# Issuing queue and semaphore of the last projection section's store, and the order of the SSM output matmuls

A Trainium2 kernel in raw Bass, reviewed for correctness before it was run.

## The reference

~~~python
import math
import jax, jax.numpy as jnp
from jax import lax
import numpy as np
D_MODEL = 1024
BATCH = 1
SEQ = 512
DEPTH = 1
HEAD_DIM = 64
HEADS_PER_GROUP = D_MODEL // 2 // HEAD_DIM
ATTN_PATTERN = ((128, 1), (512, 4), (2048, 16))
N_ATTN_GROUPS = len(ATTN_PATTERN)
ATTN_WIDTH = HEADS_PER_GROUP * HEAD_DIM
QKV_GROUP_WIDTH = N_ATTN_GROUPS * ATTN_WIDTH
BLK = 128
SSM_WIDTH = D_MODEL // 2
SSM_GROUP = 16
SSM_GROUPS = SSM_WIDTH // SSM_GROUP
SSM_STATE = 64
DT_MIN = 1e-3
DT_MAX = 1e-1
D_FF = ((8 * D_MODEL + 3 * 256 - 1) // (3 * 256)) * 256
EPS = 1e-6
IN_COLS = 3 * QKV_GROUP_WIDTH + SSM_WIDTH + 2 * D_MODEL
SPLIT_POINTS = (QKV_GROUP_WIDTH, 2 * QKV_GROUP_WIDTH, 3 * QKV_GROUP_WIDTH,
                3 * QKV_GROUP_WIDTH + SSM_WIDTH, 3 * QKV_GROUP_WIDTH + SSM_WIDTH + D_MODEL)
kernel_name = "hybrid_gated_dilated_attn_s5_swiglu"
def rms_norm(t, gain):
    t32 = t.astype(jnp.float32)
    y = t32 * lax.rsqrt(jnp.mean(t32 * t32, axis=-1, keepdims=True) + EPS) * gain.astype(jnp.float32)
    return y.astype(t.dtype)
def head_rms_norm(t, gain):
    t32 = t.astype(jnp.float32)
    return t32 * lax.rsqrt(jnp.mean(t32 * t32, axis=-1, keepdims=True) + EPS) * gain.astype(jnp.float32)
def dilated_window_attention(q, k, v, window, dilation):
    b_, L, H, E = q.shape
    span = window // dilation
    unit = dilation * BLK
    Lp = -(-L // unit) * unit
    M = Lp // dilation
    nb = M // BLK
    def to_blocks(t):
        t = jnp.pad(t, ((0, 0), (0, Lp - L), (0, 0), (0, 0)))
        t = t.reshape(b_, M, dilation, H, E).transpose(0, 2, 3, 1, 4)
        return t.reshape(b_, dilation, H, nb, BLK, E)
    def with_prev(t):
        prev = jnp.pad(t[:, :, :, :-1], ((0, 0), (0, 0), (0, 0), (1, 0), (0, 0), (0, 0)))
        return jnp.concatenate([prev, t], axis=4)
    qb = to_blocks(q)
    kw = with_prev(to_blocks(k))
    vw = with_prev(to_blocks(v))
    s = jnp.einsum('brhnqe,brhnke->brhnqk', qb, kw) * (HEAD_DIM ** -0.5)
    qi = jnp.arange(BLK)[:, None]
    ki = jnp.arange(2 * BLK)[None, :]
    dist = BLK + qi - ki
    blk = jnp.arange(nb)[:, None, None]
    mask = (dist >= 0) & (dist <= span) & (blk * BLK + ki - BLK >= 0)
    s = jnp.where(mask, s, -jnp.inf)
    m = jnp.max(s, axis=-1, keepdims=True)
    p = jnp.exp(s - m)
    denom = jnp.sum(p, axis=-1, keepdims=True)
    o = jnp.einsum('brhnqk,brhnke->brhnqe', p, vw) / denom
    lse = (m + jnp.log(denom))[..., 0]
    o = o.reshape(b_, dilation, H, M, E).transpose(0, 3, 1, 2, 4).reshape(b_, Lp, H, E)[:, :L]
    lse = lse.reshape(b_, dilation, H, M).transpose(0, 3, 1, 2).reshape(b_, Lp, H)[:, :L]
    return o, lse
def dilated_attention(q, k, v, g_q, g_k):
    b_, L, _ = q.shape
    shape = (b_, L, N_ATTN_GROUPS, HEADS_PER_GROUP, HEAD_DIM)
    q = head_rms_norm(q.reshape(shape), g_q)
    k = head_rms_norm(k.reshape(shape), g_k)
    v = v.reshape(shape).astype(jnp.float32)
    outs, lses = [], []
    for gi, (window, dilation) in enumerate(ATTN_PATTERN):
        o, lse = dilated_window_attention(q[:, :, gi], k[:, :, gi], v[:, :, gi], window, dilation)
        outs.append(o)
        lses.append(lse)
    w = jax.nn.softmax(jnp.stack(lses, axis=0), axis=0)
    out = jnp.sum(w[..., None] * jnp.stack(outs, axis=0), axis=0)
    return out.reshape(b_, L, ATTN_WIDTH)
def _complex_linear_combine(e1, e2):
    a1r, a1i, b1r, b1i = e1
    a2r, a2i, b2r, b2i = e2
    ar = a2r * a1r - a2i * a1i
    ai = a2r * a1i + a2i * a1r
    br = a2r * b1r - a2i * b1i + b2r
    bi = a2r * b1i + a2i * b1r + b2i
    return (ar, ai, br, bi)
def s5_ssm(u, lam_re, lam_im, log_dt, b_re, b_im, c_re, c_im, d_skip):
    b_, L, _ = u.shape
    u = u.astype(jnp.float32)
    lr = lam_re.astype(jnp.float32)
    li = lam_im.astype(jnp.float32)
    dt = jnp.exp(log_dt.astype(jnp.float32))[:, None]
    mag = jnp.exp(lr * dt)
    ang = li * dt
    abar_re = mag * jnp.cos(ang)
    abar_im = mag * jnp.sin(ang)
    nr = abar_re - 1.0
    ni = abar_im
    den = lr * lr + li * li
    cr = ((nr * lr + ni * li) / den)[..., None]
    ci = ((ni * lr - nr * li) / den)[..., None]
    br = b_re.astype(jnp.float32)
    bi = b_im.astype(jnp.float32)
    bbar_re = cr * br - ci * bi
    bbar_im = cr * bi + ci * br
    ug = u.reshape(b_, L, SSM_GROUPS, SSM_GROUP)
    bu_re = jnp.einsum('blgc,gpc->lbgp', ug, bbar_re)
    bu_im = jnp.einsum('blgc,gpc->lbgp', ug, bbar_im)
    a_re = jnp.broadcast_to(abar_re[None, None], (L, 1, SSM_GROUPS, SSM_STATE))
    a_im = jnp.broadcast_to(abar_im[None, None], (L, 1, SSM_GROUPS, SSM_STATE))
    _, _, xr, xi = lax.associative_scan(_complex_linear_combine, (a_re, a_im, bu_re, bu_im), axis=0)
    y = (jnp.einsum('lbgp,gcp->blgc', xr, c_re.astype(jnp.float32))
         - jnp.einsum('lbgp,gcp->blgc', xi, c_im.astype(jnp.float32)))
    return y.reshape(b_, L, SSM_WIDTH) + d_skip.astype(jnp.float32) * u
def setup_inputs(seed: int = 0) -> dict:
    key = jax.random.key(seed)
    ks = jax.random.split(key, 24)
    f32 = jnp.float32
    def normal(k, shape, scale):
        return jax.random.normal(k, shape, f32) * scale
    n_idx = jnp.arange(SSM_STATE, dtype=f32)
    return {
        "x": normal(ks[0], (BATCH, SEQ, D_MODEL), 1.0),
        "g_mix": 1.0 + normal(ks[1], (DEPTH, D_MODEL), 0.02),
        "w_in": normal(ks[2], (DEPTH, D_MODEL, IN_COLS), D_MODEL ** -0.5),
        "g_q": 1.0 + normal(ks[3], (DEPTH, HEAD_DIM), 0.02),
        "g_k": 1.0 + normal(ks[4], (DEPTH, HEAD_DIM), 0.02),
        "w_attn_proj": normal(ks[5], (DEPTH, ATTN_WIDTH, D_MODEL), ATTN_WIDTH ** -0.5),
        "lambda_re": -0.5 + normal(ks[6], (DEPTH, SSM_GROUPS, SSM_STATE), 0.01),
        "lambda_im": math.pi * n_idx + normal(ks[7], (DEPTH, SSM_GROUPS, SSM_STATE), 0.01),
        "log_dt": jax.random.uniform(ks[8], (DEPTH, SSM_GROUPS), f32, math.log(DT_MIN), math.log(DT_MAX)),
        "b_re": normal(ks[9], (DEPTH, SSM_GROUPS, SSM_STATE, SSM_GROUP), (2 * SSM_GROUP) ** -0.5),
        "b_im": normal(ks[10], (DEPTH, SSM_GROUPS, SSM_STATE, SSM_GROUP), (2 * SSM_GROUP) ** -0.5),
        "c_re": normal(ks[11], (DEPTH, SSM_GROUPS, SSM_GROUP, SSM_STATE), (2 * SSM_STATE) ** -0.5),
        "c_im": normal(ks[12], (DEPTH, SSM_GROUPS, SSM_GROUP, SSM_STATE), (2 * SSM_STATE) ** -0.5),
        "d_skip": normal(ks[13], (DEPTH, SSM_WIDTH), 1.0),
        "w_glu_a": normal(ks[14], (DEPTH, SSM_WIDTH, D_MODEL), SSM_WIDTH ** -0.5),
        "w_glu_b": normal(ks[15], (DEPTH, SSM_WIDTH, D_MODEL), SSM_WIDTH ** -0.5),
        "w_out": normal(ks[16], (DEPTH, D_MODEL, D_MODEL), D_MODEL ** -0.5),
        "g_ffn": 1.0 + normal(ks[17], (DEPTH, D_MODEL), 0.02),
        "w_ffn_gate": normal(ks[18], (DEPTH, D_MODEL, D_FF), D_MODEL ** -0.5),
        "w_ffn_up": normal(ks[19], (DEPTH, D_MODEL, D_FF), D_MODEL ** -0.5),
        "w_ffn_down": normal(ks[20], (DEPTH, D_FF, D_MODEL), D_FF ** -0.5),
    }
def reference(x, g_mix, w_in, g_q, g_k, w_attn_proj, lambda_re, lambda_im, log_dt,
              b_re, b_im, c_re, c_im, d_skip, w_glu_a, w_glu_b, w_out,
              g_ffn, w_ffn_gate, w_ffn_up, w_ffn_down):
    for l in range(DEPTH):
        h = rms_norm(x, g_mix[l])
        z = h @ w_in[l]
        q, k, v, u, gate_a, gate_s = jnp.split(z, SPLIT_POINTS, axis=-1)
        a = dilated_attention(q, k, v, g_q[l], g_k[l]).astype(x.dtype)
        a_out = a @ w_attn_proj[l]
        y = s5_ssm(u, lambda_re[l], lambda_im[l], log_dt[l], b_re[l], b_im[l],
                   c_re[l], c_im[l], d_skip[l])
        y = jax.nn.gelu(y).astype(x.dtype)
        s_out = (y @ w_glu_a[l]) * jax.nn.sigmoid(y @ w_glu_b[l])
        mix = jax.nn.sigmoid(gate_a) * a_out + jax.nn.sigmoid(gate_s) * s_out
        x = x + mix @ w_out[l]
        h2 = rms_norm(x, g_ffn[l])
        x = x + (jax.nn.silu(h2 @ w_ffn_gate[l]) * (h2 @ w_ffn_up[l])) @ w_ffn_down[l]
    return x
_drawn_inputs = setup_inputs
def setup_inputs(seed=0):
    import zlib
    import numpy as np
    out = dict(_drawn_inputs(seed))
    spreads = {}
    factors = {'g_mix': 8.0,
     'g_q': 8.0,
     'g_k': 8.0,
     'lambda_re': 64.0,
     'lambda_im': 39.088,
     'log_dt': 39.408,
     'b_re': 55.128,
     'b_im': 56.256,
     'c_re': 55.448,
     'c_im': 55.392,
     'g_ffn': 3.942}
    for name, (base, spread) in spreads.items():
        noise = np.random.default_rng([zlib.crc32(name.encode()), seed]).standard_normal(out[name].shape)
        drawn = base * np.exp(spread * noise) if base else spread * noise
        out[name] = __import__('jax').numpy.asarray(drawn.astype(out[name].dtype))
    for name, factor in factors.items():
        out[name] = (out[name] * factor).astype(out[name].dtype)
    return out
~~~

## The kernel before

This version passed the check below.

Parts that the change does not touch are left out, as marked.

~~~python
from contextlib import ExitStack
import numpy as np
import concourse.bass as bass
from concourse import mybir
F32 = mybir.dt.float32
F32R = mybir.dt.float32r
ALU = mybir.AluOpType
ACT = mybir.ActivationFunctionType
AX_X = mybir.AxisListType.X
P = 128
SEQ = 512
DM = 1024
TB = SEQ // P
KT = DM // P
HD = 64
NPAIR = 4
AW = 512
FF = 2816
FT = FF // P
FB = FF // 256
EPS = 1e-6
NG = 32
NPR = NG // 2
CH = 16
CL = 8
NC = SEQ // CL
WRAW = 4
WSPL = 2
W_V0 = 0
W_U = W_V0 + 4
W_V1 = W_U + 4
W_QK = W_V1 + 4
W_V2 = W_QK + 24
W_GATE = W_V2 + 4
W_MIX = W_GATE + 16
W_OUT = W_MIX + 12
W_FFN = W_OUT + 8
W_DOWN = W_FFN + 4 * FB
W_END = W_DOWN + FT
TWO_PI = 6.283185307179586
# ... lines 41 to 43 left out
ROUND = 12582912.0
PI_BELOW = 3.1415925
NEG = -1.0e30
N_PARAMS = 3
PARAMS = 16 * N_PARAMS
SMALL = 3 + 2 * KT + CH + 4
def build(nc, t):
    with ExitStack() as ctx:
        sems = {}
        def sem(name):
            if name not in sems:
                sems[name] = ctx.enter_context(nc.semaphore(name))
            return sems[name]
        def sb(stack, name, shape, dt=F32):
            return stack.enter_context(nc.sbuf_tensor(name, shape, dt))
# ... lines 59 to 75 left out
        with nc.sbuf_tensor("early", [P, 34816], F32) as early:
# ... lines 77 to 81 left out
        x_in_f = cut(early, TB * DM)
        zs = cut(early, 2 * TB * AW).rearrange("p (b m c) -> p b m c", b=2, m=TB)
        spare = cut(early, 2 * 2 * P)
        bc_f = cut(early, 4 * NPR * CH)
        ctr_f = bc_f[:, 0:2 * NPR * CH]
        bnat = bc_f[:, 2 * NPR * CH:4 * NPR * CH].rearrange("p (r q c) -> p r q c", r=2, q=NPR)
        bb_f = cut(early, 2 * (NPR + 1) * CH)
        m8row_f = cut(early, NPR * NC)
        aB_f = cut(early, 2 * NPR * CL * CH)
        ca = cut(early, 2 * NPR * (CL + 1) * CH).rearrange("p (r q k c) -> p r q k c", r=2, q=NPR, k=CL + 1)
        toep_f = cut(early, NG * CL * CH)
        rot_f = cut(early, 2 * NPR * NC)
        uc_f = cut(early, NG * NC)
        kall_f = cut(early, 1024)
        dadd = cut(early, 4 * CH).rearrange("p (g c) -> p g c", g=4)
# ... lines 97 to 103 left out
        xt = x_in_f.rearrange("p (k t) -> p k t", k=KT)
        sq = zs.rearrange("p b m c -> p (b m c)")
        uT = x_in_f[:, 0:4 * SEQ].rearrange("p (m x) -> p m x", m=4)
        w1T = x_in_f.rearrange("p (r q x) -> p r q x", r=2, q=NPR)
# ... lines 108 to 115 left out
        bb2 = toep_f[:, 2560:2560 + 2 * NPR * 2 * CH].rearrange("p (r q h c) -> p r q h c", r=2, q=NPR, h=2)
        xst = x_in_f.rearrange("p (r q h c) -> p r q h c", r=2, q=NPR, h=2)
        turned = [aB_f[:, n * 1024:(n + 1) * 1024] for n in range(4)]
        ygelu = rot_f
# ... lines 120 to 137 left out
        V_AT, V_STEP = 3072, 12544
# ... lines 139 to 153 left out
        shares_nat = off(9984, 64)
        shares_flat = off(10048, P)
        sgb = off(13856, 2048).rearrange("p (m t) -> p m t", m=4)
        x1 = off(0, 4096).rearrange("p (k t) -> p k t", k=KT)
        x1_sq = off(4096, 4096).rearrange("p (k t) -> p k t", k=KT)
        s_raw = off(8192, FT * SEQ).rearrange("p (m t) -> p m t", m=FT)
        sg = off(19456, 1024).rearrange("p (m t) -> p m t", m=2)
        y_out = off(4096, 4096).rearrange("p (k t) -> p k t", k=KT)
        ps = ctx.enter_context(nc.psum_tensor("ps", [P, 8, 512], F32))
        z_d = nc.dram_tensor("z_d", (9, SEQ, AW), F32, kind="Internal").ap()
        u_d = nc.dram_tensor("u_d", (NG * CH, CL, NC), F32, kind="Internal").ap()
        k_d = nc.dram_tensor("k_d", (NG, CH, CL * CH), F32, kind="Internal").ap()
        y_d = nc.dram_tensor("y_d", (NG * CH, CL, NC), F32, kind="Internal").ap()
        o_d = nc.dram_tensor("o_d", (SEQ, 4 * NPAIR), F32, kind="Internal").ap()
        w_d = nc.dram_tensor("w_d", (2, 2 * NPAIR, SEQ), F32, kind="Internal").ap()
        raw_landed = [sem(f"raw_landed{s}") for s in range(WRAW)]
        w_hi_done, w_lo_done = sem("w_hi_done"), sem("w_lo_done")
        gemm_steps = sem("gemm_steps")
        act_evac, dve_evac = sem("act_evac"), sem("dve_evac")
        misc_act, misc_dve = sem("misc_act"), sem("misc_dve")
        params_in = sem("params_in")
        xt_loaded = [sem(f"xt_loaded{n}") for n in range(TB)]
        gains_in, ident_in = sem("gains_in"), sem("ident_in")
        sq_done, sq_sum, norm_sums, norm_eps, norm_done = (
            sem("sq_done"), sem("sq_sum"), sem("norm_sums"), sem("norm_eps"), sem("norm_done"))
        norm_spread = sem("norm_spread")
        z_root, z_newton = sem("z_root"), sem("z_newton")
        zt_k_in, yT_in = sem("zt_k_in"), sem("yT_in")
        act_tab, dve_tab, pool_tab = sem("act_tab"), sem("dve_tab"), sem("pool_tab")
        hT_hi_done, hT_lo_done = sem("hT_hi_done"), sem("hT_lo_done")
        h2_hi_done, h2_lo_done, x1_squared, x1_added, x1_sums, norm2_eps, norm2_done, norm2_spread = (
            sem("h2_hi_done"), sem("h2_lo_done"), sem("x1_squared"), sem("x1_added"), sem("x1_sums"), sem("norm2_eps"),
            sem("norm2_done"), sem("norm2_spread"))
        ffn_evac, silu_done = sem("ffn_evac"), sem("silu_done")
        u_stored, uc_loaded = sem("u_stored"), sem("uc_loaded")
        z_stored, z_sq, z_sum, z_scaled, z_step = sem("z_stored"), sem("z_sq"), sem("z_sum"), sem("z_scaled"), sem("z_step")
        w1_filled, kall_done, kall_out = sem("w1_filled"), sem("kall_done"), sem("kall_out")
        k_stored, toep_in, xst_zeroed = sem("k_stored"), sem("toep_in"), sem("xst_zeroed")
        s_done, scan_step, xst_done, y_done = sem("s_done"), sem("scan_step"), sem("xst_done"), sem("y_done")
        y_stored, yT_hi_done, yT_lo_done = sem("y_stored"), sem("yT_hi_done"), sem("yT_lo_done")
        zt_qk_in, zt_v_in = sem("zt_qk_in"), sem("zt_v_in")
        qk_turned, scores_done, prob_done, prob_turned, o_done = (
            sem("qk_turned"), sem("scores_done"), sem("prob_done"), sem("prob_turned"), sem("o_done"))
        stats_done, stats_out, stats_in = sem("stats_done"), sem("stats_out"), sem("stats_in")
        cmb_dve, cmb_act, shares_done, shares_turned, shares_flat_done, shares_stored, spread_used, a_done, aT_hi_done, aT_lo_done = (
            sem("cmb_dve"), sem("cmb_act"), sem("shares_done"), sem("shares_turned"), sem("shares_flat_done"), sem("shares_stored"),
            sem("spread_used"), sem("a_done"),
            sem("aT_hi_done"), sem("aT_lo_done"))
        shares_spread = [sem(f"shares_spread{i}") for i in range(NPAIR)]
        glu_done, mix_mul, mix_done, mix_hi_done, mix_lo_done = (
            sem("glu_done"), sem("mix_mul"), sem("mix_done"), sem("mix_hi_done"), sem("mix_lo_done"))
        x1_in = sem("x1_in")
        s_raw_done, s_hi_done, s_lo_done = sem("mid_done"), sem("mid_hi_done"), sem("mid_lo_done")
        down_done, out_done, out_stored = sem("down_done"), sem("out_done"), sem("out_stored")
        MA_C, MA_W1, MA_K, MA_Y = 1, 5, 6, 10
        MD_W1, MD_S = 4, 5
        MA_PAIR, MD_PAIR = 11, 15
        MA_ATT, MD_ATT = MA_Y + NPAIR * MA_PAIR, MD_S + NPAIR * MD_PAIR
        def ma_probT(u):
            return 3 + u + 1
        def md_scores(u):
            return 3 + u + 1 + max(0, (u - 2) // 2)
        def md_out(n):
            return 3 + min(8, 2 * n + 4) + n + 1
        AE_U, DE_U = 0, 4
        AE_Z, DE_Z = AE_U + 18, DE_U + 18
        AE_G, DE_G = AE_Z + 16, DE_Z + 16
        AE_GLU, DE_GLU = AE_G + 8, DE_G + 8
        DE_MIX = DE_GLU + 8
        DE_OUT = DE_MIX + 8
        def wait_apart(eng, *waits):
            values = [eng.to_reg(value) for _, value in waits]
            eng.wait_ge(params_in, PARAMS)
            for (s, _), value in zip(waits, values):
                eng.wait_ge(s, value)
        def store_z(eng, sec, par):
            eng.dma_start(z_d[bass.ds(sec, 1)].rearrange("s (m p) c -> p (s m) c", p=P),
                          zs[:, bass.ds(par, 1)].rearrange("p b m c -> p (b m) c")).then_inc(z_stored, 16)
        TAB = {}
        ctx.enter_context(nc.allow_non_contiguous_dma(reason="small parameters"))
# ... lines 234 to 239 left out
        def _(sp):
# ... lines 241 to 254 left out
            for j in range(4):
                load(W_U + j, j, in_cols(9))
            sp.wait_ge(act_evac, AE_U + 2)
            sp.wait_ge(dve_evac, 2)
            store_z(sp, 6, 0)
            for j in range(4):
                load(W_V1 + j, j, in_cols(7))
            sp.wait_ge(dve_evac, DE_U + 2)
            sp.dma_start(u_d.rearrange("(m p) j c -> p m (j c)", p=P), uT).then_inc(u_stored, 16)
            load(W_QK, 0, in_cols(0))
            sp.wait_ge(u_stored, 16)
            ug = u_d.rearrange("(g h) j c -> h g j c", h=CH)
            for j in range(CL):
                sp.dma_start(uc[(CL - 1 - j) * CH:(CL - j) * CH], ug[:, :, j, :]).then_inc(uc_loaded, 16)
            for j in range(1, 4):
                load(W_QK + j, j, in_cols(0))
            sp.wait_ge(act_evac, AE_U + 4)
            sp.wait_ge(dve_evac, DE_U + 4)
            store_z(sp, 7, 1)
            with sp.Fori(1, 6) as c:
                for j in range(4):
                    load(W_QK + 4 * c + j, j, in_cols(c))
            for j in range(4):
                load(W_V2 + j, j, in_cols(8))
            for j in range(4):
                load(W_GATE + j, j, in_cols(10))
            def load_rows(sec, dst, i, done):
                src = z_d[sec][:, bass.ds(i * P, P)]
                if sec % 3 == 0:
                    sp.dma_start(dst.rearrange("p (n c) -> p n c", n=TB), src.rearrange("(n p) c -> p n c", p=P)
                                 ).then_inc(done, 16)
                else:
                    v = src.rearrange("(m a b) c -> a m b c", a=4, b=4)
                    for b in range(4):
                        sp.dma_start(dst[:, b * P:(b + 1) * P], v[:, :, b]).then_inc(done, 16)
            def load_pair(i, sections):
                for s in sections:
                    load_rows(s, off(s * 512, 512), i, zt_qk_in if s < 4 else zt_k_in)
            def load_values(i):
                for g in range(3):
                    load_rows(6 + g, late[:, bass.ds((i % 2) * V_STEP + (V_AT + g * 512), 512)], i, zt_v_in)
            sp.wait_ge(z_stored, 16 * 7)
            load_pair(0, range(4))
            sp.wait_ge(z_stored, 16 * 8)
            load_pair(0, (4, 5))
            sp.wait_ge(act_evac, AE_Z)
            sp.wait_ge(dve_evac, DE_Z)
            store_z(sp, 8, 0)
            sp.wait_ge(z_stored, 16 * 9)
            load_values(0)
            sp.wait_ge(y_stored, 16 * CL)
            with sp.Fori(1, NPAIR) as i:
                load(W_GATE + 4 * i, 0, in_cols(i + 10))
                sp.wait_ge(qk_turned, 6 * i)
                load_pair(i, range(6))
                load(W_GATE + 4 * i + 1, 1, in_cols(i + 10))
                sp.wait_ge(o_done, 4 * i - 3)
                load_values(i)
                for j in range(2, 4):
                    load(W_GATE + 4 * i + j, j, in_cols(i + 10))
            w = W_MIX
            for mat, c in (("b", 0), ("a", 0), ("b", 1), ("a", 1), ("p", 0), ("p", 1)):
                src = t[{"b": "w_glu_b", "a": "w_glu_a", "p": "w_attn_proj"}[mat]]
                for j in range(2):
                    sp.wait_ge(w_lo_done, w - WRAW + 1)
                    for h in range(2):
                        sp.dma_start(w_raw[:, w % WRAW, h * 512:(h + 1) * 512],
                                     cols(src, c)(j, h)).then_inc(raw_landed[w % WRAW], 16)
                    w += 1
            for c in range(2):
                for j in range(4):
                    load(W_OUT + 4 * c + j, j, cols(t["w_out"], c))
                if c == 0:
                    sp.wait_ge(aT_lo_done, 4)
                    sp.dma_start(x1, t["xt"]).then_inc(x1_in, 16)
            with sp.Fori(0, FB) as f:
                for j in range(4):
                    sp.wait_ge(w_lo_done, W_FFN - WRAW + 1 + j + 4 * f)
                    for h, name in enumerate(("w_ffn_gate", "w_ffn_up")):
                        sp.dma_start(w_raw[:, j, h * 512:(h + 1) * 512].rearrange("p (k c) -> p k c", k=2),
                                     t[name][2 * j * P:(2 * j + 2) * P, bass.ds(f * 256, 256)]
                                     .rearrange("(k p) c -> p k c", p=P)).then_inc(raw_landed[j], 16)
            def down(w, j, row):
                sp.wait_ge(w_lo_done, w - WRAW + 1)
# ... lines 339 to 351 left out
        def _(pool):
# ... lines 353 to 424 left out
            n = 1
            while n < NC:
                by = lambda a: a.unsqueeze(2).to_broadcast([P, NPR, n])
                cmul(rot[:, 0, :, n:2 * n], rot[:, 1, :, n:2 * n], rot[:, 0, :, 0:n], rot[:, 1, :, 0:n],
# ... lines 429 to 432 left out
                n *= 2
            tab(pool.tensor_copy(m8row, sv[M8].unsqueeze(2).to_broadcast([P, NPR, NC])))
            tab(pool.memset(m8row[:, :, 0:1], 0.0))
            TAB["all"] = n_tab[0]
# ... lines 437 to 446 left out
            pool.wait_ge(s_done, 1)
            pool.memset(xst, 0.0).then_inc(xst_zeroed, 1)
            pool.wait_ge(misc_act, MA_Y)
            for i in range(CL):
# ... lines 451 to 463 left out
            for c in range(2):
                for m in range(4):
                    pool.wait_ge(dve_evac, DE_G + 4 * c + m + 1)
                    g = gate[:, 8 + 4 * c + m]
                    pool.tensor_tensor(g, g, sgb[:, m], ALU.mult).then_inc(glu_done, 1)
# ... lines 469 to 491 left out
        def _(act):
            hi = rounder(act)
            def evac(out, m, w_last, func=ACT.Copy):
                act.wait_ge(gemm_steps, 4 * w_last + m + 1)
                nc.scalar.activation(out, ps[:, m], func).then_inc(act_evac, 1)
            def evac_rows(out, m, w_last):
                act.wait_ge(gemm_steps, 4 * w_last + m + 1)
                nc.scalar.activation(out, ps[:, m], ACT.Copy, scale=norm_row[:, m:m + 1]).then_inc(act_evac, 1)
            def squares(half):
                nc.scalar.activation(sq[:, half * 2048:half * 2048 + 2048], x_in_f[:, half * 2048:half * 2048 + 2048],
# ... lines 502 to 524 left out
            for m in (0, 2):
                evac_rows(zs[:, 0, m], m, W_V0 + 3)
            for j in range(1, 5):
                hi(W_U + j, j)
            def z_squares(c):
                act.wait_ge(act_evac, AE_Z - 12 + 2 * c)
                act.wait_ge(dve_evac, DE_Z - 12 + 2 * c)
                if not isinstance(c, int) or c > 0:
                    wait_apart(act, (z_sum, c))
                zc = zs[:, bass.ds(c % 2, 1)].rearrange("p b m c -> p (b m c)")
                nc.scalar.activation(zsq[:, 0:2048], zc, ACT.Square).then_inc(z_sq, 1)
            def z_roots(c):
                wait_apart(act, (z_sum, c + 1))
                nc.scalar.activation(z_r, z_r, ACT.Sqrt).then_inc(z_root, 1)
            def z_leaves(c):
                wait_apart(act, (z_stored, 16 * c + 32), (z_scaled, c + 1))
                store_z(act, c, c % 2)
            def z_chunk(w0, c, first):
                hi(w0 + 4 * c + 1, 1)
                if not first:
                    z_squares(c - 1)
                hi(w0 + 4 * c + 2, 2)
                hi(w0 + 4 * c + 3, 3)
                if not first:
                    z_roots(c - 1)
                hi(w0 + 4 * c + 4, 4)
                if first:
                    act.wait_ge(z_stored, 16)
                else:
                    z_leaves(c - 1)
                for m in (0, 2):
                    evac_rows(zs[:, bass.ds(c % 2, 1), m].rearrange("p b c -> p (b c)"), m, w0 + 4 * c + 3)
            for j in range(1, 5):
                hi(W_V1 + j, j)
            for m in (0, 2):
                evac_rows(zs[:, 1, m], m, W_V1 + 3)
            z_chunk(W_QK, 0, True)
            z_chunk(W_QK, 1, False)
            act.wait_ge(uc_loaded, 16 * CL)
            for f in (0, 2, 4, 6):
                act.wait_ge(w1_filled, f + 1)
                nc.scalar.activation(w1T[:, f // 4, f % 4 * 4:f % 4 * 4 + 4].rearrange("p q x -> p (q x)"),
                                     ps[:, 4 + f % 4], ACT.Copy).then_inc(misc_act, 1)
            act.wait_ge(kall_done, 1)
            nc.scalar.activation(kall_f[:, 0:512], ps[:, 4], ACT.Copy).then_inc(misc_act, 1)
            with act.Fori(2, 7) as c:
                z_chunk(W_QK, c, False)
            by_group = ygelu.rearrange("p (q h c) -> p q h c", q=NPR, h=2)
            for b in range(4):
                act.wait_ge(y_done, 1 + max(0, b - 1))
                if b < 2:
                    nc.scalar.activation(by_group[:, 0:8, b], ps[:, 4 + b].rearrange("p (q c) -> p q c", q=8),
                                         ACT.Gelu_apprx_tanh).then_inc(misc_act, 1)
                else:
                    nc.scalar.activation(ygelu[:, b * 512:(b + 1) * 512], ps[:, 4 + b], ACT.Gelu_apprx_tanh
                                         ).then_inc(misc_act, 1)
            with act.Fori(0, NPAIR // 2) as i2:
                for b in range(2):
                    i = i2 * 2 + b
                    hi(W_GATE + 1 + 4 * i, 1)
                    for g in range(3):
                        act.wait_ge(qk_turned, 6 * i + g + 1)
                        nc.scalar.activation(qT[:, g], ps[:, 4 + g], ACT.Copy, scale=gqk[:, 2:3]).then_inc(misc_act, 1)
                    for u in range(9):
                        if u < 8:
                            act.wait_ge(misc_dve, MD_S + md_scores(u) + MD_PAIR * i)
                            n, h = u // 2, u % 2
                            if u >= 2:
                                act.wait_ge(prob_turned, 8 * i + u - 1)
                            k0 = 0 if n else P
                            nc.scalar.activation(prob[:, u % 2, k0:256], negs[:, u % 2, k0:256], ACT.Exp, scale=-1.0,
                                                 bias=ost[b][:, 0, n, h, 0:1],
                                                 accum_out=ost[b][:, 0, n, h, 1:2])
                            nc.scalar.activation(prob[:, u % 2, 256:512], negs[:, u % 2, 256:512], ACT.Exp, scale=-1.0,
                                                 bias=ost[b][:, 1, n, h, 0:1],
                                                 accum_out=ost[b][:, 1, n, h, 1:2]).then_inc(prob_done, 1)
                        if u == 5:
                            act.wait_ge(yT_in, 32)
                            nc.scalar.activation(yT_hi[:, bass.ds(i, 1)].rearrange("p m (c i) -> p (m c) i", i=CL),
                                                 yT_raw[:, bass.ds(i, 1)].rearrange("p m (i c) -> p (m c) i", i=CL),
                                                 ACT.Copy).then_inc(yT_hi_done, 1)
                        if u >= 1:
                            v = u - 1
# ... lines 608 to 614 left out
                    for m in range(4):
                        g = gate[:, bass.ds(i * 4 + m, 1)].rearrange("p b c -> p (b c)")
                        act.wait_ge(dve_evac, DE_Z + m + 1 + 4 * i)
                        nc.scalar.activation(g, g, ACT.Sigmoid).then_inc(act_evac, 1)
            w = W_MIX
            hi(w + 1, w + 1)
# ... lines 621 to 655 left out
            def second_row(k):
                act.wait_ge(dve_evac, DE_MIX + k + 1)
                nc.scalar.activation(h2_hi[:, k], x1[:, k], ACT.Copy, scale=gffnT[:, k:k + 1]).then_inc(h2_hi_done, 1)
                nc.scalar.activation(x1_sq[:, k], x1[:, k], ACT.Square).then_inc(x1_squared, 1)
# ... lines 660 to 694 left out
        def _(dve):
            lo = subtracter(dve)
            V = nc.vector
# ... lines 698 to 702 left out
            def evac_rows(out, m, w_last):
                dve.wait_ge(gemm_steps, 4 * w_last + m + 1)
                V.tensor_scalar(out, ps[:, m], norm_row[:, m:m + 1], None, ALU.mult).then_inc(dve_evac, 1)
            dve.wait_ge(gains_in, 16)
            for j in range(4):
# ... lines 708 to 737 left out
            for m in (1, 3):
                evac_rows(zs[:, 0, m], m, W_V0 + 3)
            dve.wait_ge(norm_spread, 1)
            V.tensor_copy(norm_all[:, :], ps[:, 7]).then_inc(norm_eps, 1)
# ... lines 742 to 744 left out
            for m in range(4):
# ... lines 746 to 748 left out
                V.tensor_tensor(uT[:, m].rearrange("p (j c) -> p j c", j=CL),
                                ps[:, 4 + m].rearrange("p (c j) -> p j c", j=CL),
                                norm_all[:, :].rearrange("p (c j) -> p j c", j=CL), ALU.mult).then_inc(dve_evac, 1)
            for j in range(2, 5):
                lo(W_V1 + j, j)
            for m in (1, 3):
                evac_rows(zs[:, 1, m], m, W_V1 + 3)
            def z_sums(c):
                dve.wait_ge(z_sq, c + 1)
# ... lines 758 to 762 left out
            def z_scale(c):
                zh = zs[:, bass.ds(c % 2, 1)].rearrange("p b m (g e) -> p (b m g) e", e=HD)
                wait_apart(dve, (z_root, c + 1))
                V.tensor_tensor(z_t, z_r, z_r, ALU.mult).then_inc(z_newton, 1)
# ... lines 767 to 774 left out
            def z_chunk(c, first=False, also=()):
# ... lines 776 to 787 left out
                for step in also[1:2]:
                    step()
                dve.wait_ge(z_stored, 16 * c + 16)
                for m in (1, 3):
                    evac_rows(zs[:, bass.ds(c % 2, 1), m].rearrange("p b c -> p (b c)"), m, W_QK + 4 * c + 3)
            z_chunk(0, True)
            z_chunk(1)
# ... lines 795 to 816 left out
            grid = lambda a: a.rearrange("p (q c) -> p q c", q=NPR)
            cut_c = lambda a: grid(a)[:, :, 0:NC - 1]
            def to_states(r, half_step, op):
                for h in range(2):
                    rows = slice(64 * h, 64 * h + 64)
                    ins = V.tensor_tensor(xst[rows, r, :, h, 1:NC], cut_c(turned[r])[rows], cut_c(tmp)[rows], op)
                    if r == 0 or h == 0:
                        half_step(ins)
# ... lines 825 to 859 left out
            with dve.Fori(0, NPAIR // 2) as i2:
                for b in range(2):
# ... lines 862 to 892 left out
                    for m in range(4):
                        dve.wait_ge(gemm_steps, 4 * (W_GATE + 3) + m + 1 + 16 * i)
                        V.tensor_tensor(gate[:, bass.ds(i * 4 + m, 1)].rearrange("p b c -> p (b c)"), ps[:, m],
                                        norm_all[:, :], ALU.mult).then_inc(dve_evac, 1)
            n_cmb = [0]
            def step(ins, sync=True):
# ... lines 899 to 922 left out
            def gated(c, w):
                for m in range(4):
                    dve.wait_ge(gemm_steps, 4 * (w + 3) + m + 1)
                    dve.wait_ge(act_evac, AE_G + 4 * c + m + 1)
                    V.tensor_tensor(sgb[:, m], sgb[:, m], ps[:, m], ALU.mult).then_inc(dve_evac, 1)
            w = W_MIX
            for j in range(1, 4):
# ... lines 930 to 948 left out
            for c in range(2):
                lo(w + 1, w + 1)
                lo(w + 2, w + 2)
                for m in range(4):
                    dve.wait_ge(gemm_steps, 4 * (w + 1) + m + 1)
                    ga = gate[:, 4 * c + m]
                    V.tensor_tensor(ga, ga, ps[:, m], ALU.mult).then_inc(dve_evac, 1)
                    dve.wait_ge(dve_evac, DE_GLU + 4 * c + m + 1)
                    dve.wait_ge(glu_done, 4 * c + m + 1)
                    V.tensor_tensor(ga, ga, gate[:, 8 + 4 * c + m], ALU.add).then_inc(mix_done, 1)
# ... lines 959 to 967 left out
            def residual(c):
                for m in range(4):
                    dve.wait_ge(gemm_steps, 4 * (W_OUT + 4 * c + 3) + m + 1)
                    V.tensor_tensor(x1[:, 4 * c + m], x1[:, 4 * c + m], ps[:, 4 * c + m], ALU.add).then_inc(dve_evac, 1)
            for j in range(1, 5):
                lo(W_OUT + j, j)
# ... lines 974 to 1029 left out
        def _(pe):
            T = nc.tensor
# ... lines 1032 to 1085 left out
            def alternating(a0, d0):
                def free(m):
                    pe.wait_ge(act_evac if m % 2 == 0 else dve_evac, (a0 if m % 2 == 0 else d0) + m // 2 + 1)
                return free
            run(columns(W_V1, 4, by_token, h_acts, alternating(0, 0)))
# ... lines 1091 to 1093 left out
            pe.wait_ge(misc_act, MA_C)
            pe.wait_ge(dve_evac, DE_U + 2)
            for f in range(8):
                if f >= 4:
# ... lines 1098 to 1100 left out
                                      aB[:, f // 4, f % 4 * 4 + x].rearrange("p k c -> p (k c)"), ident[:, :])
                ins.then_inc(w1_filled, 1)
            pe.wait_ge(misc_act, MA_C + 3)
            for q in range(NPR):
                for r in range(2):
                    ins = T.matmul(ps[32 * (q % 4):32 * (q % 4) + 32, 4, q // 4 * P:(q // 4 + 1) * P],
                                   bb2[:, r, q].rearrange("p h c -> p (h c)"),
                                   ca[:, r, q, 0:CL].rearrange("p k c -> p (k c)"), start=r == 0, stop=r == 1)
            ins.then_inc(kall_done, 1)
            with pe.Fori(2, 4) as c:
                run(columns(W_QK + 4 * c, 4, by_token, h_acts, alternating(AE_U + 2 + 2 * c, DE_U + 2 + 2 * c)))
            pe.wait_ge(uc_loaded, 16 * CL)
            pe.wait_ge(misc_act, MA_K)
            pe.wait_ge(misc_dve, MD_W1)
            for r in range(2):
                for q in range(NPR):
                    for h in range(2):
                        ins = T.matmul(ps[64 * h:64 * h + 64, 4 + 2 * r + q // 8, q % 8 * NC:(q % 8 + 1) * NC],
                                       w1T[:, r, q, 64 * h:64 * h + 64], uc[:, 2 * q + h], start=True, stop=True)
            ins.then_inc(s_done, 1)
            with pe.Fori(4, 7) as c:
                run(columns(W_QK + 4 * c, 4, by_token, h_acts, alternating(AE_U + 2 + 2 * c, DE_U + 2 + 2 * c)))
            pe.wait_ge(xst_done, 1)
            pe.wait_ge(toep_in, 16 * CL)
            def y_at(q, h):
                return (4 + h, q * NC) if q < 8 else (4 + q // 4, (q % 4 * 2 + h) * NC)
            def from_kernel(q):
                for h in range(2):
                    bank, at = y_at(q, h)
                    for c in range(2):
                        ins = T.matmul(ps[64 * c:64 * c + 64, bank, at:at + NC], toep[:, 2 * q + h, 64 * c:64 * c + 64],
                                       uc[:, 2 * q + h], start=False, stop=True, skip_group_check=True)
                return ins
            def out_rows(r, q):
                return ca[:, r, q, 1:CL + 1].rearrange("p k c -> p (k c)")
            for q in range(8):
                for r in range(2):
                    for c in range(2):
                        for h in range(2):
                            T.matmul(ps[64 * c:64 * c + 64, 4 + h, q * NC:(q + 1) * NC],
                                     out_rows(r, q)[64 * h:64 * h + 64, 64 * c:64 * c + 64],
                                     xst[64 * h:64 * h + 64, r, q, h], start=r == 0, stop=r == 1)
            for q in range(8):
                ins = from_kernel(q)
            ins.then_inc(y_done, 1)
            for b in (2, 3):
                for q in range(4 * b, 4 * b + 4):
                    at = q % 4 * 2 * NC
                    for r in range(2):
                        T.matmul(ps[:, 4 + b, at:at + 2 * NC], out_rows(r, q), xst[:, r, q].rearrange("p h c -> p (h c)"),
                                 start=r == 0, stop=r == 1)
                for q in range(4 * b, 4 * b + 4):
                    ins = from_kernel(q)
                ins.then_inc(y_done, 1)
            def scores(i, n):
                heads = (slice(0, 64), slice(64, 128))
                k0 = 0 if n else P
                q = slice(n * P, (n + 1) * P)
                for h in range(2):
                    if n:
                        pe.wait_ge(misc_dve, MD_S + md_scores(2 * n - 2 + h) + MD_PAIR * i)
                    T.matmul(ps[:, 4 + h, k0:256], qT[heads[h], 0, q], kT[heads[h], 0, n * P - P + k0:n * P + P],
                             start=True, stop=True)
                for g in (1, 2):
                    for h in range(2):
                        ins = T.matmul(ps[:, 4 + h, (g + 1) * P:(g + 2) * P], qT[heads[h], g, q], kT[heads[h], g, q],
                                       start=True, stop=True)
                        if g == 2:
                            ins.then_inc(scores_done, 1)
            def turn_prob(i, u):
                pe.wait_ge(prob_done, 8 * i + u + 1)
                if u:
                    pe.wait_ge(misc_act, MA_Y + ma_probT(u - 1) + MA_PAIR * i)
                for x in range(0 if u // 2 else 1, 4):
                    ins = T.transpose(ps[:, 6, x * P:(x + 1) * P], prob[:, u % 2, x * P:(x + 1) * P], ident[:, :])
                ins.then_inc(prob_turned, 1)
            def values(i, n, b):
                pe.wait_ge(misc_act, MA_Y + ma_probT(2 * n + 1) + MA_PAIR * i)
                if n == 0:
                    pe.wait_ge(zt_v_in, 16 * 9 * i + 16 * 9)
                else:
                    pe.wait_ge(misc_dve, MD_S + md_out(n - 1) + MD_PAIR * i)
                terms = ([(0, 0, n - 1)] if n else []) + [(0, 1, n), (1, 2, n), (1, 3, n)]
                for s, blk, key in terms:
                    g = (0, 0, 1, 2)[blk]
                    for h in range(2):
                        ins = T.matmul(ps[h * HD:(h + 1) * HD, 7, s * P:(s + 1) * P], vt[b][:, g, key, h * HD:(h + 1) * HD],
                                       probT[:, (2 * n + h) % 4, blk * P:(blk + 1) * P],
                                       start=blk in ((0 if n else 1), 2), stop=blk in (1, 3))
                ins.then_inc(o_done, 1)
            pe.wait_ge(act_evac, AE_Z)
            pe.wait_ge(dve_evac, DE_Z)
            with pe.Fori(0, NPAIR // 2) as i2:
                for b in range(2):
# ... lines 1195 to 1197 left out
                    def gate_bank_free(m):
                        pe.wait_ge(dve_evac, DE_Z - 3 + m + 4 * i)
                    gates = columns(W_GATE + 4 * i, 4, by_feature, h_acts, gate_bank_free)
                    for s in range(6):
# ... lines 1202 to 1226 left out
            def by_act(a0):
                return lambda m: pe.wait_ge(act_evac, a0 + m + 1)
            def by_dve(d0):
                return lambda m: pe.wait_ge(dve_evac, d0 + m + 1)
            pe.wait_ge(yT_lo_done, 4)
            w = W_MIX
# ... lines 1233 to 1248 left out
            def ffn(f, j):
                w = W_FFN + j + 4 * f
                pe.wait_ge(w_lo_done, w + 1)
                for m in range(4):
                    if j == 0:
                        if isinstance(f, int):
                            pe.wait_ge(dve_evac, DE_MIX + m + 1)
                        else:
                            pe.wait_ge(ffn_evac, 4 * f - 3 + m)
# ... lines 1258 to 1268 left out
            pe.wait_ge(x1_added, KT - 1)
            pe.wait_ge(dve_evac, DE_OUT)
            for n in range(TB):
                ins = T.matmul(ps[:, 4, 2 * n:2 * n + 2], x1_sq[:, 0, n * P:(n + 1) * P], ones[:, 0:2], start=True, stop=True)
# ... lines 1273 to 1308 left out
def parameters(p):
# ... lines 1310 to 1314 left out
    eye16 = np.tile(np.eye(CH, dtype=np.float32), (P // CH, 1))
    gains = [np.tile(p[name].reshape(HD, 1), (2, 1)) for name in ("g_q", "g_k")]
# ... lines 1317 to 1321 left out
def kernel(**inputs):
# ... lines 1323 to 1328 left out
    for name, a in {**large, **parameters(inputs), **constants()}.items():
# ... lines 1330 to 1333 left out
        dram[name] = nc.dram_tensor("in_" + name, a.shape, mybir.dt.from_np(a.dtype), kind="ExternalInput").ap()
    dram["out"] = nc.dram_tensor("out_0", (DM, SEQ), F32, kind="ExternalOutput").ap()
# ... lines 1336 to 1339 left out
~~~

## The change

The store of the last value section to `z_d[8]` moves from the SP queue to the ACT queue and gets its own semaphore, `last_z_stored`. SP then no longer has to wait for both evacuation counters and issue that store before it loads the first pair's values. On the tensor engine, the state-to-output matmuls for all sixteen group pairs are issued first, with the split-head pairs interleaved with the full-width ones. The Toeplitz matmuls then follow in one run that raises `y_done` after pairs 7, 11 and 15.

~~~diff
--- before.py
+++ after.py
@@ -185,8 +185,9 @@
             sem("h2_hi_done"), sem("h2_lo_done"), sem("x1_squared"), sem("x1_added"), sem("x1_sums"), sem("norm2_eps"),
             sem("norm2_done"), sem("norm2_spread"))
         ffn_evac, silu_done = sem("ffn_evac"), sem("silu_done")
         u_stored, uc_loaded = sem("u_stored"), sem("uc_loaded")
+        last_z_stored = sem("last_z_stored")
         z_stored, z_sq, z_sum, z_scaled, z_step = sem("z_stored"), sem("z_sq"), sem("z_sum"), sem("z_scaled"), sem("z_step")
         w1_filled, kall_done, kall_out = sem("w1_filled"), sem("kall_done"), sem("kall_out")
         k_stored, toep_in, xst_zeroed = sem("k_stored"), sem("toep_in"), sem("xst_zeroed")
         s_done, scan_step, xst_done, y_done = sem("s_done"), sem("scan_step"), sem("xst_done"), sem("y_done")
@@ -296,12 +297,9 @@
             sp.wait_ge(z_stored, 16 * 7)
             load_pair(0, range(4))
             sp.wait_ge(z_stored, 16 * 8)
             load_pair(0, (4, 5))
-            sp.wait_ge(act_evac, AE_Z)
-            sp.wait_ge(dve_evac, DE_Z)
-            store_z(sp, 8, 0)
-            sp.wait_ge(z_stored, 16 * 9)
+            sp.wait_ge(last_z_stored, 16)
             load_values(0)
             sp.wait_ge(y_stored, 16 * CL)
             with sp.Fori(1, NPAIR) as i:
                 load(W_GATE + 4 * i, 0, in_cols(i + 10))
@@ -568,8 +566,11 @@
             act.wait_ge(kall_done, 1)
             nc.scalar.activation(kall_f[:, 0:512], ps[:, 4], ACT.Copy).then_inc(misc_act, 1)
             with act.Fori(2, 7) as c:
                 z_chunk(W_QK, c, False)
+            act.wait_ge(act_evac, AE_Z)
+            act.wait_ge(dve_evac, DE_Z)
+            act.dma_start(z_d[8].rearrange("(m p) c -> p m c", p=P), zs[:, 0]).then_inc(last_z_stored, 16)
             by_group = ygelu.rearrange("p (q h c) -> p q h c", q=NPR, h=2)
             for b in range(4):
                 act.wait_ge(y_done, 1 + max(0, b - 1))
                 if b < 2:
@@ -1132,27 +1133,25 @@
                                        uc[:, 2 * q + h], start=False, stop=True, skip_group_check=True)
                 return ins
             def out_rows(r, q):
                 return ca[:, r, q, 1:CL + 1].rearrange("p k c -> p (k c)")
-            for q in range(8):
-                for r in range(2):
-                    for c in range(2):
-                        for h in range(2):
-                            T.matmul(ps[64 * c:64 * c + 64, 4 + h, q * NC:(q + 1) * NC],
-                                     out_rows(r, q)[64 * h:64 * h + 64, 64 * c:64 * c + 64],
-                                     xst[64 * h:64 * h + 64, r, q, h], start=r == 0, stop=r == 1)
-            for q in range(8):
-                ins = from_kernel(q)
-            ins.then_inc(y_done, 1)
             for b in (2, 3):
+                for q in range(4 * b - 8, 4 * b - 4):
+                    for r in range(2):
+                        for c in range(2):
+                            for h in range(2):
+                                T.matmul(ps[64 * c:64 * c + 64, 4 + h, q * NC:(q + 1) * NC],
+                                         out_rows(r, q)[64 * h:64 * h + 64, 64 * c:64 * c + 64],
+                                         xst[64 * h:64 * h + 64, r, q, h], start=r == 0, stop=r == 1)
                 for q in range(4 * b, 4 * b + 4):
                     at = q % 4 * 2 * NC
                     for r in range(2):
                         T.matmul(ps[:, 4 + b, at:at + 2 * NC], out_rows(r, q), xst[:, r, q].rearrange("p h c -> p (h c)"),
                                  start=r == 0, stop=r == 1)
-                for q in range(4 * b, 4 * b + 4):
-                    ins = from_kernel(q)
-                ins.then_inc(y_done, 1)
+            for q in range(NPR):
+                ins = from_kernel(q)
+                if q in (7, 11, 15):
+                    ins.then_inc(y_done, 1)
             def scores(i, n):
                 heads = (slice(0, 64), slice(64, 128))
                 k0 = 0 if n else P
                 q = slice(n * P, (n + 1) * P)
~~~

## The check

The check is the build for the chip, then a run in the instruction-level simulator with its race detector on. The run must end, and the outputs must be finite and agree with the reference within bounds. The ways it can end:

A. it passes
B. a data race: two accesses to the same memory (SBUF, PSUM or DRAM) that nothing orders, a PSUM bank conflict among them
C. a semaphore race: a wait that different increments can meet, or an increment or clear that is not ordered with a wait and can change what the wait sees
D. deadlock or hang: instructions wait on each other for ever, whether the build finds the cycle, the simulator stops, or the run times out
E. NaN or inf turns up in an output or on the way
F. wrong values: finite, but they differ from the reference by more than the check allows
G. a read of memory that was never written or still holds another tile's data, or an access out of bounds
H. the build refuses the kernel: no space, an operand or instruction that the hardware rules do not allow, or a check of the builder such as low-precision accumulation
I. the chip stops the program with an error

## The review, before the run

**Store of section 8.** `zs[:, 0]` is filled in trip 6 of `z_chunk`, with ACT writing m = 0, 2 and DVE writing m = 1, 3.
- ACT counts 2 (V0) + 2 (V1) + 7·2 = 18, which equals `AE_Z`.
- DVE counts 2 + 4 (`uT`) + 2 + 14 = 22, which equals `DE_Z`.
- ACT waits for both before its `dma_start`, including its own `act_evac`. The DMA therefore cannot read an unfinished evacuation.
- Source `zs[:, 0]` is [128, 4, 512], and `z_d[8].rearrange("(m p) c -> p m c", p=P)` has the same shape. Both are F32, and ACT already issues stores of this kind.

**`z_stored` after the removal.** SP adds 16 for section 6 and 16 for section 7. ACT adds 16 for each of c = 0..5, giving 128 in total.
- The largest remaining waits are SP's `16 * 8` = 128, `z_leaves(5)` at 112, and DVE's `16 * c + 16` = 112 at c = 6. All can be met, and no visible wait asks for 144.
- ACT's stores on this semaphore stay serial, because `z_leaves(c)` waits for `16 * c + 32` before it issues.
- Store 8 can be in flight together with store 5. The separate semaphore means neither can satisfy the other's wait.
- `last_z_stored` has one increment of 16 and one wait for 16.

**Readers of `z_d[8]` and reuse of `zs`.** Only `load_values` reads section 8, on SP, after `sp.wait_ge(last_z_stored, 16)`.
- Sections 6 and 7 are covered by the earlier `z_stored` waits.
- SP's direct waits on `AE_Z` and `DE_Z` are gone. They remain implied, because ACT makes them before issuing the DMA that SP waits for.
- Whatever was ordered after the old store, through SP and `zt_v_in`, is still ordered after the new one. `load_values(0)` has at least the predecessors it had before.

**Deadlock.** ACT now waits for `DE_Z` before the GELUs.
- DVE's last two z evacuations need PE's GEMM of chunk 6 and `z_stored` at 112. Both come before PE's y section and before this ACT wait.
- The weight splits DVE needs reach at most W_GATE, and ACT's `hi(w0 + 4 * c + 4, 4)` in trip 6 already covers that.
- `xst_done` comes from the scan, not from the GELU results. No visible dependency leads from the GELUs back to `DE_Z`.

**PSUM order.** The Trainium skill page "PSUM — Partial Sum Buffer" says a starting matmul clears written-bits over its whole bank in the quadrants it writes. Order within each bank is therefore what counts.
- Banks 4 and 5 before: state matmuls q = 0..7, then kernel matmuls 0..7. After: q = 0..3, then q = 4..7, then kernel 0..7, with only bank 6 and bank 7 work between.
- Bank 6 keeps states 8..11 then kernel 8..11. Bank 7 keeps 12..15 likewise.
- The sequence of starts and adds in each bank is the same as in the passing version. Bits, rounding order and any existing bank-wide clearing are unchanged.
- The loop bounds `4 * b - 8 .. 4 * b - 4` give 0..3 and 4..7, so no pair is lost or doubled.
- `h` still separates row halves into different banks, so row tiles do not share a bank.

**`y_done`.** It reaches 1 after q = 7 (banks 4 and 5 complete), 2 after q = 11 (bank 6), and 3 after q = 15 (bank 7).
- ACT waits for 1, 1, 2, 3 on banks 4..7. The increment sits on the last matmul that `from_kernel` returns.
- Within this stretch, while ACT reads banks 4 and 5, PE writes only 6 and 7.
- PE makes no fewer waits before its first write to banks 6 and 7, since `xst_done` and `toep_in` still come first.

**Other checks.** The state matmuls use the same operands as before. The Toeplitz matmuls still follow the `toep_in` wait. One extra semaphore is within the limit.

**Least trust:** ACT's new wait on `DE_Z`, because parts of DVE's `z_chunk` and scan interleaving are not shown. A hidden DVE wait on a GELU result before its last evacuation would close a cycle, but nothing visible suggests one.

Chances: A 90%, B 3%, C 1%, D 3%, E 0.5%, F 1.5%, G 0.5%, H 0.4%, I 0.1%.

Forecast: A.

## The result

The version passed the check.

## An earlier try

An earlier version of this change failed with a semaphore race:

~~~text
SemaphoreRace: SP (I-219) waits for semaphore $145 z_stored >= 128, which can be met by Activation (I-1350) (incremented it to 128) and also by Activation (I-1379) (incremented it to 144): on hardware the wait may pass after either.
~~~

From that version to this one:

~~~diff
--- before.py
+++ after.py
@@ -180,18 +180,19 @@
         z_root, z_newton = sem("z_root"), sem("z_newton")
         zt_k_in, yT_in = sem("zt_k_in"), sem("yT_in")
         act_tab, dve_tab, pool_tab = sem("act_tab"), sem("dve_tab"), sem("pool_tab")
         hT_hi_done, hT_lo_done = sem("hT_hi_done"), sem("hT_lo_done")
         h2_hi_done, h2_lo_done, x1_squared, x1_added, x1_sums, norm2_eps, norm2_done, norm2_spread = (
             sem("h2_hi_done"), sem("h2_lo_done"), sem("x1_squared"), sem("x1_added"), sem("x1_sums"), sem("norm2_eps"),
             sem("norm2_done"), sem("norm2_spread"))
         ffn_evac, silu_done = sem("ffn_evac"), sem("silu_done")
         u_stored, uc_loaded = sem("u_stored"), sem("uc_loaded")
+        last_z_stored = sem("last_z_stored")
         z_stored, z_sq, z_sum, z_scaled, z_step = sem("z_stored"), sem("z_sq"), sem("z_sum"), sem("z_scaled"), sem("z_step")
         w1_filled, kall_done, kall_out = sem("w1_filled"), sem("kall_done"), sem("kall_out")
         k_stored, toep_in, xst_zeroed = sem("k_stored"), sem("toep_in"), sem("xst_zeroed")
         s_done, scan_step, xst_done, y_done = sem("s_done"), sem("scan_step"), sem("xst_done"), sem("y_done")
         y_stored, yT_hi_done, yT_lo_done = sem("y_stored"), sem("yT_hi_done"), sem("yT_lo_done")
         zt_qk_in, zt_v_in = sem("zt_qk_in"), sem("zt_v_in")
         qk_turned, scores_done, prob_done, prob_turned, o_done = (
             sem("qk_turned"), sem("scores_done"), sem("prob_done"), sem("prob_turned"), sem("o_done"))
         stats_done, stats_out, stats_in = sem("stats_done"), sem("stats_out"), sem("stats_in")
@@ -291,19 +292,19 @@
                 for s in sections:
                     load_rows(s, off(s * 512, 512), i, zt_qk_in if s < 4 else zt_k_in)
             def load_values(i):
                 for g in range(3):
                     load_rows(6 + g, late[:, bass.ds((i % 2) * V_STEP + (V_AT + g * 512), 512)], i, zt_v_in)
             sp.wait_ge(z_stored, 16 * 7)
             load_pair(0, range(4))
             sp.wait_ge(z_stored, 16 * 8)
             load_pair(0, (4, 5))
-            sp.wait_ge(z_stored, 16 * 9)
+            sp.wait_ge(last_z_stored, 16)
             load_values(0)
             sp.wait_ge(y_stored, 16 * CL)
             with sp.Fori(1, NPAIR) as i:
                 load(W_GATE + 4 * i, 0, in_cols(i + 10))
                 sp.wait_ge(qk_turned, 6 * i)
                 load_pair(i, range(6))
                 load(W_GATE + 4 * i + 1, 1, in_cols(i + 10))
                 sp.wait_ge(o_done, 4 * i - 3)
                 load_values(i)
@@ -562,19 +563,19 @@
                 act.wait_ge(w1_filled, f + 1)
                 nc.scalar.activation(w1T[:, f // 4, f % 4 * 4:f % 4 * 4 + 4].rearrange("p q x -> p (q x)"),
                                      ps[:, 4 + f % 4], ACT.Copy).then_inc(misc_act, 1)
             act.wait_ge(kall_done, 1)
             nc.scalar.activation(kall_f[:, 0:512], ps[:, 4], ACT.Copy).then_inc(misc_act, 1)
             with act.Fori(2, 7) as c:
                 z_chunk(W_QK, c, False)
             act.wait_ge(act_evac, AE_Z)
             act.wait_ge(dve_evac, DE_Z)
-            store_z(act, 8, 0)
+            act.dma_start(z_d[8].rearrange("(m p) c -> p m c", p=P), zs[:, 0]).then_inc(last_z_stored, 16)
             by_group = ygelu.rearrange("p (q h c) -> p q h c", q=NPR, h=2)
             for b in range(4):
                 act.wait_ge(y_done, 1 + max(0, b - 1))
                 if b < 2:
                     nc.scalar.activation(by_group[:, 0:8, b], ps[:, 4 + b].rearrange("p (q c) -> p q c", q=8),
                                          ACT.Gelu_apprx_tanh).then_inc(misc_act, 1)
                 else:
                     nc.scalar.activation(ygelu[:, b * 512:(b + 1) * 512], ps[:, 4 + b], ACT.Gelu_apprx_tanh
                                          ).then_inc(misc_act, 1)
~~~

## Which parts matter

Each of these was run through the same check:

- the change without its part at lines 300 to 303 (from `sp.wait_ge(act_evac, AE_Z)`) of the kernel before: failed with a data race ("RaceCondition: Single-core race (core 0) / WRITE(z_d) without proper synchronization with prior op WRITE(z_d) that updates last_z_stored to 16, but this WRITE only waited on last_z_stored >= 0. Both are SDMA packets (numbered per (queue, engine) ring, over the whole run, in the order their producers registered them): prior is packets on HWDGE queue of Activation (qActDynamicHW) engines 0,1,2,3,4,5,6,7,8,9,10,11,12,13,14,15 (#6 on engine 0); current is packets on HWDGE queue of SP (qSPDynamicHW) engines 0,1,2,3,4,5,6,7,8,9,10,11,12,13,14,15 (#126 on engin")
- the change without its part at lines 572 to 572 (from `by_group = ygelu.rearrange("p (q h c) -> p q h c", q=NPR, h=2)`) of the kernel before: deadlocked ("DeadlockException: Deadlock detected! / simulate(): machine quiescent with 29 timeline(s) still parked — deadlock: /   core 0 I-1083: parked on SemWait { wait: SyncWait { sync_type: semaphore, id: 171, ant_name: Some("stats_done"), wait_mode: sem_ge_imm, wait_value: Some(4), wait_reg: None }, receive_overhead_ns: 8 }")
- the change without its part at lines 1136 to 1147 (from `for q in range(8):`) of the kernel before: failed with a data race ("PsumBankConflict: PSUM bank conflict (core 0): PE WRITE(ps) and the earlier Activation READ(ps) both use PSUM bank 4, partitions 0-31, and nothing orders them: the earlier instruction is Activation instruction #100 and engine PE is only synchronized with Activation instructions through #93. Two engines may not access one 2048-byte PSUM bank within the same 32-partition quadrant at the same time, reads included and whether or not their bytes overlap (here partitions 0-127 on Activation and 0-63 on PE): the bank is one single-ported RAM per partition and t")

## Why

The change moves one store to another queue and reorders one stretch of PE work. It holds because the store got its own semaphore and because no bank receives another of these matmuls after its `y_done` step.

**The counter for the stores.** `z_stored` now collects eight stores. SP stores sections 6 and 7, and ACT stores 0 to 5 through `z_leaves`, so the total is 8 · 16 = 128. `z_leaves(c)` waits for `(z_stored, 16 * c + 32)`, so section 5 leaves only at 112. SP's `sp.wait_ge(z_stored, 16 * 8)` can then be met by that store alone.

The earlier try decides this place. It issued `store_z(act, 8, 0)`, which raised `z_stored` from 128 to 144. ACT waits for `AE_Z` and `DE_Z` before that store, but for no `z_stored` value of 128. Stores 5 and 8 could be in flight together, and the tool reported that the wait for 128 could be met by either.

In the kernel before, SP issued store 8 itself, after its own wait for 128. Moving the store to ACT dropped that order. With `last_z_stored` there is one increment of 16 and one wait for 16. Stores 5 and 8 may still overlap, but they no longer share a count.

**The data of section 8.** ACT waits for `act_evac` at 18 and `dve_evac` at 22 before its `dma_start`, so all four evacuations into `zs[:, 0]` are done. Store 4 used the same half of `zs`. Both engines pass `z_stored` at 112 before they refill it, and 112 includes store 4. SP's removed waits on the two counters are still implied by `sp.wait_ge(last_z_stored, 16)`.

**The two halves of the move.**
- With SP's old lines kept, both queues wrote `z_d[8]`, and the run reported a data race of WRITE against WRITE on `z_d`.
- With the ACT store left out, the run deadlocked. The waiter in code order is SP at `sp.wait_ge(last_z_stored, 16)`, ahead of `load_values(0)`; the holder, the ACT store after the `z_chunk` loop, no longer exists. PE's `values` needs `zt_v_in` from that load. The message names a wait on `stats_done`. That this wait lies downstream is inferred.

**The PE order and `y_done`.** ACT waits for 1, 1, 2 and 3 before it reads banks 4, 5, 6 and 7. `y_at` puts pairs 0 to 7 in banks 4 and 5, pairs 8 to 11 in bank 6 and pairs 12 to 15 in bank 7. The steps after q = 7, 11 and 15 therefore each come after this stretch's last write to the banks they release. All state matmuls now come before the first step and the Toeplitz pairs run in bank order, so within this stretch PE does not return to a released bank.

The run without the part at lines 1136 to 1147 shows the slip. The first `y_done` step stayed early while the new tail ran `from_kernel` over all pairs. PE went back to bank 4 with nothing ordering it after ACT's read, and the run ended in a PSUM bank conflict on bank 4.

**The sums.** Within each bank the order of starts and adds is that of the version that passed. For banks 4 and 5 it is states 0 to 7, then Toeplitz 0 to 7. Only work on other banks has moved in between.

**Not settled.** Dropping SP's wait on `last_z_stored`, or raising `y_done` one pair early, was not run. DVE's `z_chunk` body is partly left out above. That it never waits for a GELU before `DE_Z` rests on the passing run.

## On a chip

The Trainium skill's page "PSUM — Partial Sum Buffer" says a starting matmul clears the written-bits of its whole bank in the quadrants it writes. If `start=True` sets that flag, each later pair's start clears the earlier pairs' bits, and `from_kernel` with `start=False` would overwrite their state terms instead of adding to them. The kernel before has the same order in each bank, and the simulator's pass does not settle this for a chip; the point rests on that page and the code.

## The review in hindsight

The forecast was right. The deciding step was "Store 8 can be in flight together with store 5. The separate semaphore means neither can satisfy the other's wait." The earlier try failed on exactly that overlap with one shared counter. The review reached it by totalling `z_stored` to 128 and noting that the wait in `z_leaves(c)` keeps ACT's stores on it serial.

Its `y_done` step, with banks 4 and 5 complete after q = 7 and PE then writing only 6 and 7, names the property whose loss gave the bank conflict in the run with that part left out. Its least trusted place, ACT's wait on `DE_Z`, was closed by the passing run.

On the PSUM bits it argued only that the order in each bank is unchanged. That is enough for this check, since the kernel before passed.

## What to carry to other kernels

When a store moves to another queue, list the waits the old queue had already made before it, because those waits may have kept two increments of one semaphore apart. If the moved store can overlap another on the same counter and a wait on it can then be met by either, give it its own semaphore and move the consumer's wait with it, or restore the wait that kept them apart. When matmuls are reordered around a release count, check for each bank that its last write comes before the step that lets another engine read it, and that any later write to the bank waits for that read.
